# A change to a kernel

A Trainium2 kernel in raw Bass. Each change is traced through the code before it is run; then its result is given, and at the end why.

## The inputs

From the reference program:

~~~python
D_MODEL = 1024
BATCH = 1
SEQ = 256
DEPTH = 1
CHUNK = 64
EPS = 1e-6
NEG_BIG = -1e30
HG_HEADS = 8
HG_DK = 128
HG_DV = 128
HG_QK = HG_HEADS * HG_DK
HG_W = HG_HEADS * HG_DV
ML_HEADS = 4
ML_DQK = 128
ML_DV = 256
ML_CONV = 4
ML_QK = ML_HEADS * ML_DQK
ML_W = ML_HEADS * ML_DV
MB_HEADS = 16
MB_P = 64
MB_GROUPS = 4
MB_N = 128
MB_CONV = 4
MB_W = MB_HEADS * MB_P
MB_CONV_DIM = MB_W + 2 * MB_GROUPS * MB_N
D_FF = 2816
FFN_CONV = 3
N_BRANCH = 3
IN_SPLITS = (HG_QK, HG_QK, HG_W, HG_W,
             2 * ML_QK, ML_W, 2 * ML_HEADS, ML_W,
             MB_W, MB_CONV_DIM, MB_HEADS,
             N_BRANCH * D_MODEL)
N_IN = sum(IN_SPLITS)
DEPTH_2 = 2
GRID_W = 64
CTX_LEN = 256
A_WIDTH = D_MODEL // 4
A_GROUPS = 4
A_GDIM = A_WIDTH // A_GROUPS
CHUNK_2 = 128
B_HEAD_DIM = 64
B_HEADS = (D_MODEL // 2) // B_HEAD_DIM
B_KV_HEADS = B_HEADS // 4
B_WIDTH = B_HEADS * B_HEAD_DIM
WINDOW = 128
BLOCK = 128
C_V_DIM = 64
C_QK_DIM = C_V_DIM // 2
C_HEADS = (D_MODEL // 4) // C_V_DIM
def setup_inputs(seed=0):
    out = dict(first_inputs(seed))
    for name, value in second_inputs(seed + 1).items():
        if name != "x":
            out[name + "_2"] = value
    return out
def setup_inputs(seed=0):
    import zlib
    import numpy as np
    out = dict(_drawn_inputs(seed))
    spreads = {}
    factors = {'hg_norm_g': 3.815,
     'ml_conv_b': 8.0,
     'ml_norm_g': 4.073,
     'mb_conv_b': 4.33,
     'ffn_conv_b': 4.489,
     'b_ada_2': 4.096,
     'norm1_g_2': 8.0,
     'norm2_g_2': 8.0,
     'a_bs_2': 8.0,
     'b_qnorm_2': 8.0,
     'b_knorm_2': 8.0,
     'b_sink_2': 8.0,
     'c_qnorm_2': 8.0,
     'c_knorm_2': 8.0,
     'c_lam_2': 8.0,
     'c_subln_2': 64.0,
     'conv_b_2': 8.0}
    for name, (base, spread) in spreads.items():
        noise = np.random.default_rng([zlib.crc32(name.encode()), seed]).standard_normal(out[name].shape)
        drawn = base * np.exp(spread * noise) if base else spread * noise
        out[name] = jnp.asarray(drawn.astype(out[name].dtype))
    for name, factor in factors.items():
        out[name] = (out[name] * factor).astype(out[name].dtype)
    return out
~~~

## The kernel

This version passes the check below. Parts that the changes do not touch are left out, as marked.

~~~python
from contextlib import ExitStack, contextmanager
import numpy as np
import concourse.bass as bass
from concourse import mybir
F32 = mybir.dt.float32
F32R = mybir.dt.float32r
U8 = mybir.dt.uint8
ALU = mybir.AluOpType
ACT = mybir.ActivationFunctionType
AX = mybir.AxisListType
P = 128
D = 1024
DT = D // P
S = 256
# ... lines 15 to 20 left out
FFT = FF // P
N_ADA = 6 * DT
RING = 3
UNIT = 256
SLOT = DT * UNIT
SLACK = 64
TOKENS_STAND, WIDE, NARROW = 0, 16, 32
FFH = FFT // 2
BANK = 512
LEVELS = [64, 32, 16, 8, 4, 2, 1]
LAYERS = 2
# ... lines 32 to 34 left out
    def __init__(self, handle):
        self.handle, self.base, self.total = handle, 0, 0
    def one(self):
        self.total += 1
        return self.handle, 1
# ... lines 40 to 42 left out
    def at(self, n):
        return self.handle, self.base + n
# ... lines 45 to 53 left out
ROW_RIDES = {"out": (1, 2), "up0": (1, 3, 4, 6, 7, 9), "down0": (0, 2, 3, 5, 6), "up1": (0, 2, 3, 5, 6, 8, 9), "down1": (0, 2, 3, 5)}
assert sum(len(v) for v in ROW_RIDES.values()) == N_ADA * P // UNIT
class Core:
    def __init__(self, nc, ctx):
        self.nc, self.ctx, self.signals = nc, ctx, {}
# ... lines 59 to 61 left out
        self.high = self.sbuf("w_high", [P, 2 * SLOT + SLACK + NARROW], F32R)
        self.mod_gains = self.sbuf("mod_gains", [P, 2, DT, 2])
        self.low = self.sbuf("w_low", [P, 2 * SLOT + SLACK + NARROW], F32R)
        self.high_ready = self.sig("weights_high_ready")
        self.low_ready = {e: self.sig(f"weights_low_ready_{e}") for e in ("pool", "dve")}
        self.stream = []
        self.released = self.sides = 0
        self.taken = 0
    def sbuf(self, name, shape, dt=F32):
        return self.ctx.enter_context(self.nc.sbuf_tensor(name + "_sb", shape, dt))
    def sig(self, name):
        if name not in self.signals:
            self.signals[name] = Signal(self.ctx.enter_context(self.nc.semaphore(name)))
        return self.signals[name]
# ... lines 76 to 98 left out
        lead = (g % 2) * (SLOT + SLACK) + self.stream[c][2]
# ... lines 100 to 108 left out
    def split_low(self, eng, g, by):
        c = self.place(g)
        if c is None or self.stream[c][1] != by:
            return
        for i, piece in enumerate(self.pieces(c)):
            eng.wait_ge(self.high_ready.handle, 2 * g + i + 1)
            at = self.shifted(c, g, piece)
            eng.tensor_tensor(self.low[:, at], self.ring[:, c % RING, piece],
                              self.high[:, at].bitcast(F32), ALU.subtract).then_inc(*self.low_ready[self.stream[c][1]].one())
    def wait_parts(self, pe, g, k, kt):
        if k in (0, (kt + 1) // 2):
            handle, before = self.low_parts(self.place(g))
            pe.wait_ge(handle, before + (1 if k == 0 else 2))
    def release(self, sp, g, side=None):
# ... lines 123 to 133 left out
    def parts(self, g, kt, n):
        at = self.shifted(self.place(g), g, slice(0, kt * n))
        v = lambda t: t[:, at].rearrange("p (k n) -> p k n", k=kt)
        return v(self.high), v(self.low)
def product(nc, out, stationary, moving, start, stop):
    (sh, sl), (mh, ml) = stationary, moving
    nc.tensor.matmul(out, sh, mh, start=start, stop=False)
    nc.tensor.matmul(out, sh, ml, start=False, stop=False)
    return nc.tensor.matmul(out, sl, mh, start=False, stop=stop)
def column_groups(nc, out, stationary, moving, start, stop):
    for c in range(0, P, 32):
        mm = nc.tensor.matmul(out[c:c + 32, :], stationary[:, c:c + 32], moving, start=start, stop=stop, skip_group_check=True,
                              tile_position=(0, c))
# ... lines 147 to 157 left out
    for _ in range(n):
        core.nc.tensor.matmul(columns.rearrange("p (a b) -> p a b", b=P), stationary, moving, start=True, stop=True, skip_group_check=True)
class Modulation:
# ... lines 161 to 164 left out
    def __init__(self, core, cond, select, bias, result, sums):
        self.core, self.cond, self.select, self.bias, self.result, self.sums = core, cond, select, bias, result, sums
        self.taken = 0
        self.multiplied, self.copied, self.summed = (core.sig(n) for n in ("mod_multiplied", "mod_copied", "mod_summed"))
    def multiply(self, pe, n, c):
        core, slot = self.core, self.core.ring[:, c % RING, :].rearrange("p (k n) -> p k n", k=DT)
# ... lines 171 to 182 left out
    def last(self, n):
# ... lines 184 to 189 left out
    def joined(self, g, j):
# ... lines 191 to 193 left out
        core, g = self.core, n // self.TOGETHER
# ... lines 195 to 210 left out
class RowModulation:
    def __init__(self, core, bias, result):
        self.core, self.bias, self.result = core, bias, result
        self.taken = 0
        self.multiplied, self.rows_ready, self.rows_in = (core.sig(n) for n in ("rows_multiplied", "cond_rows_ready", "cond_rows_loaded"))
    def dot(self, dve, n, c):
        core, slot = self.core, self.core.ring[:, c % RING, :].rearrange("p (j k) -> p j k", j=2)
# ... lines 218 to 228 left out
class Stream:
    def __init__(self, s, gain, shift, squares, weights=None, own=True):
        self.s, self.gain, self.shift, self.squares, self.weights, self.own = s, gain, shift, squares, weights, own
        self.cols = slice(s * S, (s + 1) * S)
    def pair(self, p):
        return self.squares[:, p, :].rearrange("p (a b) -> p a b", a=2)
    def v(self, t):
        return self.squares[:, t // 2, t % 2 * S:(t % 2 + 1) * S]
class TokenNorm:
    def __init__(self, core, name, X, H, streams, ident, bank, idle=None, between=(0, 0, 0)):
        self.core, self.X, self.H, self.streams, self.ident, self.bank = core, X, H, streams, ident, bank
        self.idle, self.between = idle, between
        self.n = 2 * len(streams)
        self.tokens = core.norm_tokens[:, (4 if name == "context" else 0):][:, 0:self.n]
        self.squared, self.summed, self.rooted, self.turned, self.spread_out, self.folded = (core.sig(f"{name}_norm_{n}") for n in (
            "squared", "summed", "rooted", "turned", "spread", "folded"))
        self.valued, self.highed, self.lowed = ([core.sig(f"{name}_norm_{n}_{k}") for k in range(len(streams))] for n in (
# ... lines 246 to 251 stand in the diff
        return signal.handle, self.before[id(signal)] + n
    def square(self, act, p):
        for st in self.owners:
            self.core.nc.scalar.activation(st.pair(p), self.X[:, 2 * p:2 * p + 2, st.cols], ACT.Square).then_inc(*self.squared.one())
    def root_table(self, act):
        self.core.nc.scalar.activation(self.tokens, self.core.eps[:, 0:self.n], ACT.Sqrt)
    def fold(self, dve, p):
        if not self.folds or p not in (1, 2):
            return
        dve.wait_ge(*self.at(self.squared, len(self.owners) * (p + 1)))
        if p == 2:
            dve.wait_ge(*self.at(self.folded, len(self.owners)))
        for st in self.owners:
            self.core.nc.vector.tensor_tensor(st.squares[:, 0, :], st.squares[:, 0, :], st.squares[:, p, :], ALU.add)\
                .then_inc(*self.folded.one())
    def sums(self, pe, p):
        core = self.core
# ... lines 269 to 281 left out
        core = self.core
# ... lines 283 to 294 left out
        core = self.core
# ... lines 296 to 300 left out
    def root(self, act, *biases):
        core, per = self.core, self.n // len(biases)
        act.wait_ge(*self.at(self.summed, 1))
        for i, bias in enumerate(biases):
            ins = core.nc.scalar.activation(self.tokens[:, i * per:(i + 1) * per], core.psum[:, self.bank, i * per:(i + 1) * per],
                                            ACT.Sqrt, scale=1.0 / D, bias=bias)
        ins.then_inc(*self.rooted.one())
    def reciprocal(self, dve):
        dve.wait_ge(*self.at(self.rooted, 1))
        self.core.nc.vector.reciprocal(self.tokens, self.tokens).then_inc(*self.turned.one())
    def spread(self, pe):
        core = self.core
        self.fill(1)
        pe.wait_ge(*self.at(self.turned, 1))
        for c in range(self.n):
            mm = core.nc.tensor.matmul(core.psum[:, self.bank, c * P:(c + 1) * P], self.tokens[:, c:c + 1].broadcast_to([P, P]),
                                       self.ident, start=True, stop=True, skip_group_check=True)
        mm.then_inc(*self.spread_out.one())
        self.fill(2)
    def spread_row(self, k):
        return self.core.psum[:, self.bank, k * S:(k + 1) * S]
    def value(self, dve, t, k=0):
        st = self.streams[k]
        if t == 0:
            dve.wait_ge(*self.at(self.spread_out, 1))
        self.core.nc.vector.scalar_tensor_tensor(st.v(t), self.X[:, t, st.cols], st.gain(t), self.spread_row(k), ALU.mult, ALU.mult)\
            .then_inc(*self.valued[k].one())
    def high(self, act, t, k=0):
        st = self.streams[k]
        act.wait_ge(*self.at(self.valued[k], t + 1))
        out = self.H[0][:, t, st.cols]
        if st.shift is None:
            ins = self.core.nc.scalar.activation(out, st.v(t), ACT.Copy)
        else:
            ins = self.core.nc.scalar.activation(out, st.v(t), ACT.Identity, bias=st.shift(t))
        ins.then_inc(*self.highed[k].one())
    def low(self, eng, t, k=0):
        st = self.streams[k]
        eng.wait_ge(*self.at(self.highed[k], t + 1))
        out, high = self.H[1][:, t, st.cols], self.H[0][:, t, st.cols].bitcast(F32)
        if st.shift is None:
            ins = eng.tensor_tensor(out, st.v(t), high, ALU.subtract)
        else:
            ins = eng.scalar_tensor_tensor(out, st.v(t), st.shift(t), high, ALU.add, ALU.subtract)
        ins.then_inc(*self.lowed[k].one())
    def parts(self, dve):
        for t in range(DT + 1):
            for k in range(len(self.streams)):
                if t < DT:
                    self.value(dve, t, k)
                if t >= 1:
                    self.low(dve, t - 1, k)
    def highs(self, act):
        for t in range(DT):
            for k in range(len(self.streams)):
                self.high(act, t, k)
    def operand(self, pe, t):
        for k in range(len(self.streams)):
            pe.wait_ge(*self.at(self.lowed[k], t + 1))
class TwoNorms:
    def __init__(self, first, later, eps):
        self.first, self.later, self.eps = first, later, eps
    def parts(self, dve, residual):
        first, later = self.first, self.later
        first.value(dve, 0)
        for t in range(1, DT + 1):
            if t < DT:
                first.value(dve, t)
# ... lines 369 to 375 stand in the diff
            self.first.high(act, t)
# ... lines 377 to 383 stand in the diff
    def pe(self, pe, n):
        pass
    def act(self, act, n):
        pass
    def dve(self, dve, link, n):
        pass
    def sp(self, sp, t):
        pass
class NormBehind(Hook):
    def __init__(self, norm, written, pairs):
        self.norm, self.written, self.pairs = norm, written, pairs
    def pe(self, pe, n):
        if n - 1 in self.pairs:
            self.norm.sums(pe, self.pairs[n - 1])
    def act(self, act, n):
        if n - 1 in self.pairs:
            p = self.pairs[n - 1]
            if p == DT // 2 - 1:
                self.norm.root_table(act)
            act.wait_ge(*self.written.at(2 * p + 2))
            self.norm.square(act, p)
# ... lines 405 to 410 stand in the diff
    def pe(self, pe, n):
        if 2 <= n < 6:
            self.norm.sums(pe, n - 2)
        if n == 7:
            self.norm.spread(pe)
    def act(self, act, n):
        if n == 1:
            act.wait_ge(self.norm.core.sig("context_ready").handle, 16)
        if 1 <= n < 5:
            self.norm.square(act, n - 1)
        if n == 6:
            self.norm.root(act, self.eps)
        if 9 <= n < 13:
            for t in (2 * n - 18, 2 * n - 17):
                self.norm.high(act, t)
# ... lines 426 to 436 left out
class AttentionAhead(Hook):
    def __init__(self, core, i, adaM, pv, rows=None):
        self.core, self.i, self.adaM, self.pv, self.rows = core, i, adaM, pv, rows
        self.lam_init = 0.8 - 0.6 * float(np.exp(-0.3 * i))
        self.steps = core.sig("lambda_steps")
    def act(self, act, n):
        if n == 2:
            lamc = self.core.lam
            act.wait_ge(*self.steps.at(1))
            self.core.nc.scalar.activation(lamc[:, 0:2], lamc[:, 0:2], ACT.Exp).then_inc(*self.steps.one())
    def dve(self, dve, link, n):
        core, nc, pv, lamc, scratch = self.core, self.core.nc, self.pv, self.core.lam, self.core.lam[:, 4:]
# ... lines 449 to 454 left out
        if n == (1 if self.i == 0 else 6):
            gains = core.mod_gains
            if self.rows:
                dve.wait_ge(*self.rows.multiplied.at(len(ROW_RIDES["down1"])))
# ... lines 459 to 472 left out
class Store(Hook):
    def __init__(self, core, out, X, written):
        self.core, self.out, self.X, self.written, self.stored = core, out, X, written, core.sig("output_stored")
# ... lines 476 to 478 left out
class BranchNorm:
    def __init__(self, core, b, src, gain, gate, roots, per_root, Y):
        self.core, self.b, self.src, self.gain, self.gate, self.roots, self.per, self.Y = core, b, src, gain, gate, roots, per_root, Y
        self.root0 = (0, 4, 6)[b]
        self.squared, self.summed, self.rooted, self.valued, self.high, self.low = (core.sig("branch_" + n) for n in (
            "squared", "summed", "rooted", "valued", "high_ready", "low_ready"))
    def square(self, act, p):
        flat = self.src[:, 2 * p:2 * p + 2, :]
        out = self.core.norm_sq[:, p, :].rearrange("p (a b) -> p a b", a=2)
        self.core.nc.scalar.activation(out, flat, ACT.Square).then_inc(*self.squared.one())
# ... lines 489 to 498 left out
    def root(self, act, r, bank):
        act.wait_ge(*self.summed.at(4 * self.b + (r + 1) * self.per))
        self.core.nc.scalar.activation(self.roots[r], self.core.psum[:, bank, :], ACT.Sqrt, scale=1.0 / (P * self.per),
                                       bias=self.core.eps[:, 0:1]).then_inc(*self.rooted.one())
    def reciprocal(self, dve, link, r):
        dve.wait_ge(*self.rooted.at(self.root0 + r + 1))
        link(self.core.nc.vector.reciprocal(self.roots[r], self.roots[r]))
# ... lines 506 to 526 left out
    at, n = {}, 0
    for name, w in items:
        at[name] = (n, w)
# ... lines 530 to 544 left out
def build(nc, a, out):
    with ExitStack() as ctx:
        core = Core(nc, ctx)
        sb, sig = core.sbuf, core.sig
        par = sb("par", [P, PAR_N])
        con = sb("con", [P, CON_N])
        X = sb("X", [P, DT, 2 * S])
        core.first_gain, core.first_weight = (sb(n, [P, DT])[:, :] for n in ("first_gain", "first_weight"))
        H = tuple(sb(n, [P, DT, 2 * S], F32R) for n in ("h_high", "h_low"))
        core.ones = sb("ones", [P, P])
        core.eps = sb("eps", [P, 4 + LAYERS])
        core.norm_sq = sb("norm_sq", [P, 4, 512])
        core.norm_rt = sb("norm_rt", [P, 2048])
        core.norm_tokens = sb("norm_tokens", [P, 8])
        adaM = [sb(f"modulation{i}", [P, N_ADA, 2]) for i in range(LAYERS)]
# ... lines 560 to 562 left out
        small = sb("small", [P, 64])
        core.gate_columns = sb("gate_columns", [P, ST, 3, MB_H])
        core.lam = sb("lam", [P, 4 + 64])
        def pr(name, i=0, n=1):
            o = PAR_AT[name][0] + i
            return par[:, o:o + n]
# ... lines 569 to 571 left out
        def cn(name, i=0, n=None):
# ... lines 573 to 577 left out
        ident = cn("ident")
        causal = cn("causal")
        stream, counts = core.stream, [0, 0]
# ... lines 581 to 585 left out
        def add(name, idx, low, first, lead, rides=()):
# ... lines 587 to 611 left out
        with nc.Block() as core.block:
# ... lines 613 to 624 left out
            def _(dve):
                nc.vector.memset(core.ones[:, :], 1.0)
                spread = [(1 - 0.8 + 0.6 * float(np.exp(-0.3 * i))) ** -2 for i in range(LAYERS)]
# ... lines 628 to 631 left out
            def arena(name, turned=0):
                with nc.sbuf_tensor(name, [P, HYBRID - turned * BANK], F32) as core.arena:
                    if turned:
                        with nc.sbuf_tensor("turned_" + name, [P, turned, BANK], F32R) as core.turned:
# ... lines 636 to 640 left out
            rows = RowModulation(core, pv("b_ada1", N_ADA), adaM[1])
            norm2 = TokenNorm(core, "second", X, H, [Stream(0, lambda t: pr("norm2", t), None, core.norm_sq)], ident, 3, 7, (3, 3, 6))
            with arena("arena_hybrid"):
                hybrid_block(core, a, X, H, pr, pv, cn, con, view, ident, causal, small, mod, norm2)
            def norms_of(i):
                gains, rt = core.mod_gains, core.norm_rt[:, :].rearrange("p (a b) -> p a b", a=4)
                shift = lambda s_: lambda t: adaM[i][:, t, s_:s_ + 1]
                ctx = Stream(1, lambda t: gains[:, 0, t, 1:2], shift(1), core.norm_sq)
                if i == 0:
# ... lines 650 to 667 stand in the diff
                                                                 adaM[i][:, part * DT + n_, s_:s_ + 1], X[:, n_, s_ * S:(s_ + 1) * S],
                                                                 ALU.mult, ALU.add)
                        return ins
# ... lines 671 to 677 stand in the diff
                    streams = [Stream(s_, lambda t, s_=s_: gains[:, 1, t, s_:s_ + 1], lambda t, s_=s_: adaM[i][:, 3 * DT + t, s_:s_ + 1],
                                      (core.norm_sq, rt)[s_]) for s_ in range(T // S)]
                    if last:
                        norm2 = TokenNorm(core, "second", X, H, streams, ident, 6, 7, (3, 3, 7))
                    else:
                        norm2 = TwoNorms(TokenNorm(core, "second", X, H, streams[:1], ident, 6),
                                         TokenNorm(core, "context", X, H, streams[1:], ident, 7), core.eps[:, 0:1])
                    if side:
                        rows.rows, rows.products = (held.enter_context(nc.sbuf_tensor(n, [P, 2, D], F32)) for n in (
                            "cond_rows", "mod_products"))
                    rest = out_projection(core, a, H, T, *joined, residual(2), norm2, core.eps[:, 0:1], side)
                    if last:
                        store = Store(core, out, X, written)
# ... lines 691 to 702 stand in the diff
def hybrid_block(core, a, X, H, pr, pv, cn, con, view, ident, causal, small, mod, norm2):
    nc, sig, psum = core.nc, core.sig, core.psum
    W8 = DT * S
    flat = lambda t: t.rearrange("p a b -> p (a b)")
    Y = tuple(p[:, :, S:2 * S] for p in H)
# ... lines 708 to 727 left out
    rt = core.norm_rt
# ... lines 729 to 732 left out
    at = 0
# ... lines 734 to 788 left out
        L, bank = levels[n], 3 + i % 4
# ... lines 790 to 808 left out
    def hg_queries(dve, n, h4):
        L = levels[n]
# ... lines 811 to 817 left out
        at, by = blocks(q, h4, half, 1), total(half, h4, 0)
# ... lines 819 to 826 left out
        at = blocks(k, h4, half, 0)
# ... lines 828 to 836 left out
        out, ps = (x.rearrange("p (n c) -> p n c", n=4) for x in (
            spare[:, h4 // 2, h4 % 2 * P:(h4 % 2 + 1) * P], psum[:, 3 + i % 4, 0:P]))
# ... lines 839 to 845 left out
        L, h4, ps = levels[i // GROUPS], i % GROUPS, psum[:, 3 + i % 4, :]
# ... lines 847 to 904 left out
        link = linker(act, sig("act_chain"))
# ... lines 906 to 1005 left out
    tr, trr, cb, cbr = sig("mb_x_turned"), sig("mb_x_read"), sig("mb_cb_ready"), sig("mb_cb_read")
# ... lines 1007 to 1078 left out
        bank = 5 + j % 2
# ... lines 1080 to 1196 left out
            def high(n):
                if n >= 2:
                    act.wait_ge(*done.at(n - 1))
                core.split_high(act, n)
# ... lines 1201 to 1332 left out
            def low(n):
                core.split_low(dve, n, "dve")
# ... lines 1335 to 1389 left out
                    nc.vector.tensor_reduce(mod.select, cn("ident").rearrange("p (g s) -> p s g", g=4)[:, 0:mod.ROWS, :], AX.X, ALU.add)
# ... lines 1391 to 1457 left out
    core.taken = UNITS
def out_projection(core, a, H, T, operand, order, banks, first_use, residual, norm, eps, side):
    nc, units = core.nc, 4
    acc, free = core.sig("proj_acc_ready"), core.sig("proj_bank_free")
    g0 = core.taken
    core.taken += units
    rides = ROW_RIDES["out"] if side else ()
# ... lines 1465 to 1468 left out
    norms = (norm.first, norm.later) if split else (norm,)
    whole = units - 1 if split else units
    bank = lambda i: core.psum[:, banks[i % len(banks)], :]
    with core.phase() as block:
# ... lines 1473 to 1480 left out
        def _(pe):
# ... lines 1482 to 1503 left out
            else:
                n, w = whole, core.parts(g0 + whole, DT, UNIT)
                for s_ in range(2):
                    for j in range(2):
                        i = 2 * n + 2 * s_ + j
                        pe.wait_ge(*free.at(i - len(banks) + 1))
                        for k in range(DT):
                            if s_ == 0 and j == 0:
                                core.wait_parts(pe, g0 + n, k, DT)
# ... lines 1513 to 1516 left out
                        mm.then_inc(*acc.one())
# ... lines 1518 to 1520 left out
        def _(act):
            for n in range(units):
                if n >= 1:
                    act.wait_ge(*acc.at(2 * n))
                core.split_high(act, g0 + n + 1)
                if side and n == 0:
                    act.wait_ge(side.rows_in.handle, 16)
                    core.nc.scalar.activation(side.rows[:, :, :], side.rows[:, :, :], ACT.Silu).then_inc(*side.rows_ready.one())
                if n >= 1:
                    act.wait_ge(*free.at(2 * n))
# ... lines 1531 to 1533 left out
            act.wait_ge(*free.at(2 * units))
# ... lines 1535 to 1541 left out
        def _(dve):
            for n in range(units):
# ... lines 1544 to 1548 left out
                for i in (2 * n, 2 * n + 1):
                    dve.wait_ge(*acc.at(i + 1))
                    residual(i, bank(i), (0,) if n == whole else None).then_inc(*free.one())
            if split:
                dve.wait_ge(*acc.at(2 * units + 1))
                residual(2 * units - 2, bank(2 * units), (1,)).then_inc(*free.one())
            norms[0].reciprocal(dve)
    def last_residual(dve):
# ... lines 1557 to 1563 stand in the diff
    with (nc.sbuf_tensor(f"u_high{tag}", [P, n, T], F32R) as uh, nc.sbuf_tensor(f"u_low{tag}", [P, n, T], F32R) as ul,
          nc.sbuf_tensor(f"u_filtered{tag}", [P, 4, T], F32) as tmp):
        def conv3(link, ch, o, ps):
            t = o.rearrange("p (s t) -> p s t", s=seg)
            pp = ps[:, 0:T].rearrange("p (s t) -> p s t", s=seg)
# ... lines 1569 to 1571 left out
                link(nc.vector.scalar_tensor_tensor(a, b, cw(k, ch), a, ALU.mult, ALU.add))
        for p, first in enumerate(range(0, FFT, n)):
            up(core, H, T, first, n, lambda ch: (cw(lead, ch), cb(ch)), conv3, tmp, uh, ul, None if p else norm,
               up_banks, first_use, done_before, side, ROW_RIDES[f"up{p}"] if side else (), rest)
            free = core.sig("up_bank_free")
# ... lines 1577 to 1588 stand in the diff
        m0 = side.taken
        side.taken += len(rides)
    acc, free = core.sig("up_acc_ready"), core.sig("up_bank_free")
    tap, filt, sil, prod, hi, lo = (core.sig(n) for n in (
        "up_first_tap", "up_filtered", "up_silu_ready", "up_product_ready", "up_high_ready", "up_low_ready"))
    g0 = core.taken
    core.taken += n_units
    split = isinstance(norm, TwoNorms)
    def bank(i):
        return psum[:, banks[i % len(banks)], :]
    with core.phase() as block:
# ... lines 1600 to 1603 left out
        def _(pe):
            for n in range(n_units):
                w = core.parts(g0 + n, DT, UNIT)
                together = norm is not None and n == 0
                if together and split:
                    for j in range(2):
                        for handle, value in first_use.get(banks[j], ()):
                            pe.wait_ge(handle, value)
                    for s_, each in enumerate((norm.first, norm.later)):
                        cols = slice(s_ * S, (s_ + 1) * S)
                        for k in range(DT):
                            if s_ == 0:
                                core.wait_parts(pe, g0, k, DT)
                            each.operand(pe, k)
                            for j in range(2):
                                mm = product(nc, bank(j)[:, cols], [p[:, k, j * P:(j + 1) * P] for p in w],
# ... lines 1620 to 1628 stand in the diff
                    k, j = (a_ // 2, a_ % 2) if together else (a_ % DT, a_ // DT)
                    i = 2 * n + j
                    if k == 0 and i >= len(banks):
                        pe.wait_ge(*free.at(i - len(banks) + 1))
                    elif k == 0:
                        for handle, value in first_use.get(banks[i], ()):
                            pe.wait_ge(handle, value)
                    if j == 0:
                        core.wait_parts(pe, g0 + n, k, DT)
# ... lines 1638 to 1641 left out
                    if k == DT - 1:
                        mm.then_inc(*acc.one())
        @block.vector
        def _(dve):
# ... lines 1646 to 1651 left out
            def convolve(n, j):
# ... lines 1653 to 1655 left out
                dve.sem_inc(*free.one())
# ... lines 1657 to 1674 left out
        def _(act):
            def first_tap(n, j):
                i = 2 * n + j
                w, b = lead_tap(first + n + FFT * j)
                act.wait_ge(*acc.at(i + 1))
# ... lines 1680 to 1685 left out
            def first_weights():
                act.wait_ge(*done_before.at(0))
# ... lines 1688 to 1694 left out
            for n in range(n_units + 1):
# ... lines 1696 to 1705 left out
                if n:
                    act.wait_ge(*prod.at(n))
                    nc.scalar.activation(uh[:, n - 1, :], tmp[:, 2 * ((n - 1) % 2), :], ACT.Copy).then_inc(*hi.one())
        @block.gpsimd
        def _(pool):
            for n in range(n_units):
# ... lines 1712 to 1718 stand in the diff
    units = per * DT
    kept = per * FFH
    g0 = core.taken
    core.taken += units
# ... lines 1723 to 1726 left out
    def bank(t):
        return psum[:, banks[t % len(banks)], :]
    with core.phase() as block:
# ... lines 1730 to 1736 left out
        def _(pe):
            for n in range(units):
                t, h = n // per, n % per
                w = core.parts(g0 + n, FFH, P)
                if h == 0 and t >= len(banks):
                    pe.wait_ge(*free.at(t - len(banks) + 1))
# ... lines 1743 to 1748 stand in the diff
                        pe.wait_ge(*lo.at(FFH * h + k + 1 - kept))
                    mm = product(nc, bank(t)[:, 0:T], [p[:, k, :] for p in w], [p[:, FFH * h + k, 0:T] for p in u],
                                 h == 0 and k == 0, h == per - 1 and k == FFH - 1)
                mm.then_inc(*(acc if h == per - 1 else past).one())
# ... lines 1753 to 1757 left out
        def _(act):
            for n in range(units):
# ... lines 1760 to 1762 left out
                elif n:
                    act.wait_ge(*acc.at(t))
# ... lines 1765 to 1774 left out
        def _(dve):
            link = linker(dve, core.sig("dve_chain"))
            for n in range(units):
                t, h = n // per, n % per
                if n == 0:
                    core.split_low(dve, g0 + 1, "dve")
                if n in rides:
                    side.dot(dve, m0 + rides.index(n), core.place(g0 + n) + 1)
                if n:
# ... lines 1784 to 1793 stand in the diff
    NT, NQ = 4, 2 if last else 4
    T = NQ * P
    ORDER = (6, 5, 7, 4, 2, 3, 1, 0)
    if last:
# ... lines 1798 to 1805 left out
    g0 = core.taken
    core.taken += len(ORDER)
    NC = 4 * NQ
    GAP = 3 if last else 2
    B0 = NC + GAP
    units = [("C", t, h) for t in range(NQ) for h in range(4)] + [None] * GAP + [("B", t, h) for t in range(NQ) for h in range(4)]
# ... lines 1812 to 1820 left out
    at = 0
# ... lines 1822 to 1852 left out
    E = core.norm_rt[:, :].rearrange("p (u g k) -> p u g k", u=2, g=2)
# ... lines 1854 to 1870 left out
        return sum(1 for u, _ in HU[:s] if u in SQUARED)
# ... lines 1872 to 1899 left out
    with core.phase() as block:
# ... lines 1901 to 1907 left out
        def _(pe):
# ... lines 1909 to 1995 left out
            def side_use(n, tokens):
                what, j = SIDE[n]
                bank = side_bank(n)
# ... lines 1999 to 2025 left out
            def between(s, q):
# ... lines 2027 to 2032 left out
                        second_part(st)
                if s == slot_c + 2 and q == 3:
                    turn_c()
                if (s, q) == ((NS - 1, 0) if last else (NS - 2, 3)):
# ... lines 2037 to 2044 stand in the diff
                w = core.parts(g0 + g, DT, UNIT)
                if s >= 2:
                    pe.wait_ge(*act_read.at(s - 1))
                else:
                    pe.wait_ge(*banks_read[s])
                x_first = s == min(x for x, hu in enumerate(HU) if hu[1] == 0)
                c_first = last and s == 0
                by_part = x_first or c_first
                for a_ in range(2 * DT):
                    k, e = (a_ // 2, a_ % 2) if by_part else (a_ % DT, a_ // DT)
                    t = 2 * half + e
# ... lines 2056 to 2068 stand in the diff
                first_part(st)
                second_part(st)
                if st == TAIL[-2]:
                    for n in range(6, len(SIDE)):
                        side_use(n, range(0, NQ - 1))
# ... lines 2074 to 2076 left out
        def _(act):
# ... lines 2078 to 2106 left out
            def high(g):
                if g >= 2:
                    act.wait_ge(*done.at(LAST[g - 2] + 1))
                core.split_high(act, g0 + g)
# ... lines 2111 to 2154 left out
                        nc.scalar.activation(tot[:, t, :], tot[:, t, :], ACT.Exp).then_inc(*snk_exp.one())
            def side_read(n):
                what, j = SIDE[n]
                if what == "cat":
                    act.wait_ge(*su.at(n + 1))
# ... lines 2160 to 2170 stand in the diff
                for t in range(DT):
                    norm.high(act, t)
            for s in range(NS + 1):
                if s >= 1:
# ... lines 2175 to 2190 left out
                if s == slot_b + 1:
                    act.wait_ge(*reduced.at(squares_before(slot_b + 1)))
                    nc.scalar.activation(ssq[:, 0:NQ, :], ssq[:, 0:NQ, :], ACT.Sqrt, bias=core.eps[:, 2:3])
                    nc.scalar.activation(ssk, ssk, ACT.Sqrt, scale=1.0 / 64, bias=core.eps[:, 0:1]).then_inc(*root_b.one())
                if s == slot_c + 1:
                    act.wait_ge(*reduced.at(squares_before(slot_c + 1)))
                    nc.scalar.activation(sscq[:, 0:NQ, :], sscq[:, 0:NQ, :], ACT.Sqrt, bias=core.eps[:, 3:4])
                    nc.scalar.activation(ssck, ssck, ACT.Sqrt, scale=1.0 / 32, bias=core.eps[:, 0:1]).then_inc(*root_c.one())
            for st in TAIL:
                step(st)
                if st == TAIL[2]:
# ... lines 2202 to 2205 left out
                    nc.scalar.activation(subs[:, 0:NQ, :], subs[:, 0:NQ, :], ACT.Sqrt, scale=1.0 / (64 * (1 - lam_init) ** 2),
                                         bias=core.eps[:, 4 + i:5 + i]).then_inc(*sub_s.one())
# ... lines 2208 to 2210 left out
        def _(dve):
# ... lines 2212 to 2298 left out
            def mix(u):
# ... lines 2300 to 2306 left out
                a_ = E[:, u % 2, 0, 0:nk]
                nc.vector.scalar_tensor_tensor(a_, E[:, u % 2, 1, 0:nk], cmix[:, t, h:h + 1], a_, ALU.mult, ALU.add).then_inc(*mixed.one())
# ... lines 2309 to 2349 left out
            def side_read(n):
                what, j = SIDE[n]
                if what == "mix":
                    dve.wait_ge(*su.at(n + 1))
                    for e in range(2):
                        g = 2 * j + e
                        ps = psum[:, n % 2, e * NQ * 64:(e + 1) * NQ * 64].rearrange("p (t c) -> p t c", t=NQ)
                        u_ = zau[:, 0:NQ, g * 64:(g + 1) * 64]
                        ins = nc.vector.scalar_tensor_tensor(u_, ps, pr(f"a_bs{i}", g), u_, ALU.add, ALU.mult)
                    ins.then_inc(*su_read.one())
                if what == "cat":
# ... lines 2361 to 2382 stand in the diff
            for s in range(NS + 1):
                steps = steps_in(s)
                if s >= 1:
                    prepare(s - 1)
# ... lines 2387 to 2420 left out
    banks = (2, 3, 4, 5, 0, 1)
    reads = {b: [exr.at(0)] for b in (2, 3)} | {b: [su_read.at(0)] for b in (4, 5, 0, 1)}
    order = [j for what, j in SIDE if what == "cat"]
    def joined(pe, k):
# ... lines 2425 to 2455 left out
def units_of(w, cols=UNIT):
    w = np.asarray(w)
    w = w.reshape(-1, w.shape[-2], w.shape[-1])
    L, K, N = w.shape
# ... lines 2460 to 2477 left out
    rows = lambda v: np.broadcast_to(np.asarray(v).reshape(1, -1), (P, np.asarray(v).size))
# ... lines 2479 to 2525 left out
~~~

## The check

Each version is built for the chip and then run in the instruction-level simulator with its race detector on. The run must end, and the outputs must be finite and agree with the reference within bounds. A version can fail by a data race, a semaphore race, a deadlock, NaN or inf, wrong values, a read of memory that it has not written, or a refusal by the build. The simulator fills memory that was never written with NaN and refuses most reads of bytes that still belong to an earlier tile.

## Change 1, to the kernel above

~~~diff
--- before.py
+++ after.py
@@ -246,6 +246,8 @@
             "valued", "high_ready", "low_ready"))
         self.owners = [st for st in streams if st.own]
         self.folds = all(st.own for st in streams)
+        self.begin()
+    def begin(self):
         self.before = {id(x): x.total for x in [self.squared, self.summed, self.rooted, self.turned, self.spread_out, self.folded]
                        + self.valued + self.highed + self.lowed}
     def at(self, signal, n):
@@ -369,7 +371,8 @@
             first.low(dve, t - 1)
             if t == 2:
                 residual(dve)
-        later.reciprocal(dve)
+            if t == 5:
+                later.reciprocal(dve)
         later.parts(dve)
     def highs(self, act, residual_written, between):
         for t in range(DT):
@@ -377,7 +380,8 @@
             if t == 1:
                 act.wait_ge(*residual_written)
                 self.later.square(act, DT // 2 - 1)
-        self.later.root(act, self.eps)
+            if t == 3:
+                self.later.root(act, self.eps)
         between()
         self.later.highs(act)
 class Hook:
@@ -405,6 +409,24 @@
     def dve(self, dve, link, n):
         if n - 1 in self.pairs:
             self.norm.fold(dve, self.pairs[n - 1])
+class NormsBehind(Hook):
+    def __init__(self, norms, written):
+        self.norms, self.written = norms, written
+    def act(self, act, n):
+        first, later = self.norms.first, self.norms.later
+        if n in (2, 4, 6):
+            act.wait_ge(*self.written.at(n))
+            first.square(act, n // 2 - 1)
+            later.square(act, n // 2 - 1)
+        if n == DT:
+            first.root_table(act)
+            act.wait_ge(*self.written.at(DT))
+            first.square(act, DT // 2 - 1)
+            first.root(act, self.norms.eps)
+    def dve(self, dve, link, n):
+        if n in (4, 6):
+            self.norms.first.fold(dve, n // 2 - 1)
+            self.norms.later.fold(dve, n // 2 - 1)
 class ContextAhead(Hook):
     def __init__(self, norm, eps):
         self.norm, self.eps = norm, eps
@@ -650,18 +672,21 @@
                     own = Stream(0, lambda t: core.first_gain[:, t:t + 1], shift(0), rt, core.first_weight)
                     return (TokenNorm(core, "stream", X, H, [own, Stream(0, None, None, rt, own=False)], ident, 6),
                             TokenNorm(core, "context", X, H, [ctx], ident, 7))
-                return TokenNorm(core, "stream", X, H, [ctx, Stream(0, lambda t: gains[:, 0, t, 0:1], shift(0), rt)], ident, 6, 7, (4, 3, 7)), None
+                own = Stream(0, lambda t: gains[:, 0, t, 0:1], shift(0), rt)
+                return TwoNorms(TokenNorm(core, "context", X, H, [ctx], ident, 6), TokenNorm(core, "stream", X, H, [own], ident, 7),
+                                core.eps[:, 0:1]), None
             written = sig("proj_bank_free")
             xnorm, cnorm = norms_of(0)
+            remaining = None
             feed_forward(core, "1", X, H, S, norm2, lambda k, t: pr("ff_w", k * 44 + t), lambda t: pr("ff_b", t), 2,
-                         lambda i, ps: nc.vector.tensor_tensor(X[:, i, 0:S], ps[:, 0:S], X[:, i, 0:S], ALU.add),
+                         lambda i, ps, only=None: nc.vector.tensor_tensor(X[:, i, 0:S], ps[:, 0:S], X[:, i, 0:S], ALU.add),
                          (4, 5, 6, 0, 1, 2, 7, 3), {}, sig("unit_done"), (2, 3, 4, 5, 0, 1),
                          [[NormBehind(xnorm, written, {4 * p + 3: p for p in range(4)}), ContextAhead(cnorm, core.eps[:, 0:1]),
                            AttentionAhead(core, 0, adaM[0], pv)]])
             for i in range(LAYERS):
                 last = i == LAYERS - 1
                 T = S if last else 2 * S
-                def residual(part):
+                def residual(part, i=i):
                     def f(n_, ps, only=None):
                         for s_ in only or range(T // S):
                             ins = nc.vector.scalar_tensor_tensor(X[:, n_, s_ * S:(s_ + 1) * S], ps[:, s_ * S:(s_ + 1) * S],
@@ -671,7 +696,7 @@
                     return f
                 side = None if last else rows
                 with arena(f"arena_attention{i}", 10):
-                    joined = attention_layer(core, a, i, X, H, pr, pv, cn, view, ident, small, adaM[i], xnorm,
+                    joined = attention_layer(core, a, i, X, H, pr, pv, cn, view, ident, small, adaM[i], xnorm, remaining,
                                              [written.at(n) for n in (-3, -2)])
                 with ExitStack() as held:
                     gains, rt = core.mod_gains, core.norm_rt[:, :].rearrange("p (a b) -> p a b", a=4)
@@ -691,12 +716,12 @@
                         hooks = [[store]]
                     else:
                         xnorm, _ = norms_of(i + 1)
-                        hooks = [[], [NormBehind(xnorm, written, {2 * p + 1: p for p in range(4)}), AttentionAhead(core, i + 1, adaM[i + 1], pv, rows)]]
-                    feed_forward(core, f"2_{i}", X, H, T, norm2, lambda k, t: pr(f"cw{i}", k * 44 + t), lambda t: pr(f"cb{i}", t), 1, residual(5),
+                        hooks = [[], [NormsBehind(xnorm, written), AttentionAhead(core, i + 1, adaM[i + 1], pv, rows)]]
+                    remaining = feed_forward(core, f"2_{i}", X, H, T, norm2, lambda k, t: pr(f"cw{i}", k * 44 + t), lambda t: pr(f"cb{i}", t), 1, residual(5),
                                  (2, 3, 4, 5, 0, 1, 7, 6) if last else (0, 1, 2, 3, 4, 5, 7, 6),
                                  {b: [written.at(n)] for b, n in (((2, -1), (3, 0), (4, -5), (5, -4), (0, -3), (1, -2)) if last else
                                                                   ((0, -4), (1, -3), (2, -2), (3, -1), (4, 0), (5, 1)))},
-                                 sig("proj_acc_ready"), (2, 3, 4, 5, 0, 1), hooks, side, rest)
+                                 sig("proj_acc_ready"), (2, 3, 4, 5, 0, 1), hooks, side, rest, None if last else xnorm)
             @core.block.sync
             def _(sp):
                 sp.wait_ge(store.stored.handle, 16 * DT)
@@ -1557,7 +1582,7 @@
         dve.wait_ge(*acc.at(0))
         residual(2 * units - 1, bank(2 * units + 1), (1,)).then_inc(*free.one())
     return last_residual, free
-def feed_forward(core, tag, X, H, T, norm, cw, cb, lead, residual, up_banks, first_use, done_before, down_banks, hooks, side=None, rest=None):
+def feed_forward(core, tag, X, H, T, norm, cw, cb, lead, residual, up_banks, first_use, done_before, down_banks, hooks, side=None, rest=None, following=None):
     nc = core.nc
     seg = T // S
     n = FFT if seg == 1 else FFH
@@ -1577,12 +1602,16 @@
             tiles = 2 * n
             last = {b: max(i for i in range(tiles) if up_banks[i % len(up_banks)] == b) for b in up_banks}
             first_use = {b: [free.at(last[b] + 1 - tiles)] for b in up_banks}
-            down(core, (uh, ul), T, seg == 1, down_banks, first_use, residual, hooks[p], side,
-                 ROW_RIDES[f"down{p}"] if side else ())
+            if p and following:
+                following.first.begin()
+                following.later.begin()
+            remaining = down(core, (uh, ul), T, seg == 1, down_banks, first_use, residual, hooks[p], side,
+                             ROW_RIDES[f"down{p}"] if side else (), following if p else None)
             written = core.sig("proj_bank_free")
             lastd = {b: max(i for i in range(DT) if down_banks[i % len(down_banks)] == b) for b in down_banks}
             first_use = {b: [written.at(lastd[b] + 1 - DT)] for b in down_banks}
             done_before = core.sig("proj_acc_ready")
+        return remaining
 def up(core, H, T, first, n_units, lead_tap, conv3, tmp, uh, ul, norm, banks, first_use, done_before, side=None, rides=(), rest=None):
     nc, psum = core.nc, core.psum
     if side:
@@ -1620,9 +1649,9 @@
                                              [p[:, k, cols] for p in H], k == 0, k == DT - 1)
                                 if s_ and k == DT - 1:
                                     mm.then_inc(*acc.one())
-                            if s_ == 0 and k == 4:
+                            if s_ == 0 and k == 2:
                                 norm.later.sums(pe, DT // 2 - 1)
-                            if s_ == 0 and k == 6:
+                            if s_ == 0 and k == 5:
                                 norm.later.spread(pe)
                     continue
                 for a_ in range(2 * DT):
@@ -1712,7 +1741,7 @@
                 pool.wait_ge(*hi.at(n + 1))
                 nc.gpsimd.tensor_tensor(ul[:, n, :], tmp[:, 2 * (n % 2), :], uh[:, n, :].bitcast(F32), ALU.subtract)\
                     .then_inc(*lo.one())
-def down(core, u, T, both, banks, first_use, residual, hooks, side, rides):
+def down(core, u, T, both, banks, first_use, residual, hooks, side, rides, norms=None):
     nc, psum = core.nc, core.psum
     acc, free, past, lo = (core.sig(n) for n in ("proj_acc_ready", "proj_bank_free", "proj_first_half_done", "up_low_ready"))
     per = 2 if both else 1
@@ -1743,6 +1772,21 @@
                 elif h == 0:
                     for handle, value in first_use.get(banks[t], ()):
                         pe.wait_ge(handle, value)
+                if norms and n == units - 1:
+                    for i, s_ in ((t, 1), (t + 1, 0)):
+                        if s_ == 0:
+                            pe.wait_ge(*free.at(i - len(banks) + 1))
+                        for k in range(FFH):
+                            if s_ == 1:
+                                core.wait_parts(pe, g0 + n, k, FFH)
+                            mm = product(nc, bank(i)[:, s_ * S:(s_ + 1) * S], [p[:, k, :] for p in w],
+                                         [p[:, k, s_ * S:(s_ + 1) * S] for p in u], k == 0, k == FFH - 1)
+                            if s_ == 0 and k == 5:
+                                norms.first.sums(pe, DT // 2 - 1)
+                            if s_ == 0 and k == 9:
+                                norms.first.spread(pe)
+                        mm.then_inc(*acc.one())
+                    continue
                 for k in range(FFH):
                     core.wait_parts(pe, g0 + n, k, FFH)
                     if t == 0:
@@ -1784,10 +1828,14 @@
                     core.split_low(dve, g0 + n + 1, "dve")
                 if h == per - 1:
                     dve.wait_ge(*acc.at(t + 1))
-                    residual(t, bank(t)).then_inc(*free.one())
+                    residual(t, bank(t), (1,) if norms and n == units - 1 else None).then_inc(*free.one())
                 for hook in hooks:
                     hook.dve(dve, link, n)
-def attention_layer(core, a, i, X, H, pr, pv, cn, view, ident, small, adaM, norm, banks_read):
+    def last_residual(dve):
+        dve.wait_ge(*acc.at(0))
+        residual(DT - 1, bank(DT), (0,)).then_inc(*free.one())
+    return last_residual, free
+def attention_layer(core, a, i, X, H, pr, pv, cn, view, ident, small, adaM, norm, remaining, banks_read):
     nc, sig, psum = core.nc, core.sig, core.psum
     last = i == LAYERS - 1
     lam_init = 0.8 - 0.6 * float(np.exp(-0.3 * i))
@@ -2037,8 +2085,6 @@
                     turn_b(0)
                 if s == NS - 1 and q == 1:
                     turn_b(1)
-            if last:
-                norm.spread(pe)
             for s in range(NS):
                 w_, half = HU[s]
                 g = ORDER.index(w_)
@@ -2056,13 +2102,18 @@
                     if s == FIRST[g] and e == 0:
                         core.wait_parts(pe, g0 + g, k, DT)
                     if e == 0 and x_first:
-                        pe.wait_ge(*norm.at(norm.lowed[1 if last else 0], k + 1))
+                        own = norm.later if last else norm
+                        pe.wait_ge(*own.at(own.lowed[0], k + 1))
                     if e == 0 and c_first:
-                        pe.wait_ge(*norm.at(norm.lowed[0], k + 1))
+                        norm.first.operand(pe, k)
                     mm = product(nc, psum[:, s % 2, e * S:(e + 1) * S], [p[:, k, t * P:(t + 1) * P] for p in H],
                                  [p[:, k, :] for p in w], k == 0 and not (by_part and e), k == DT - 1 and not (by_part and e == 0))
                     if a_ == 2 * DT - 1:
                         mm.then_inc(*done.one())
+                    if c_first and a_ == 5:
+                        norm.later.sums(pe, DT // 2 - 1)
+                    if c_first and a_ == 11:
+                        norm.later.spread(pe)
                     if a_ % (DT // 2) == DT // 2 - 1:
                         between(s, a_ // (DT // 2))
             for st in TAIL:
@@ -2160,11 +2211,7 @@
                     nc.scalar.activation(H[0][:, j, 0:T], psum[:, side_bank(n), 0:T], ACT.Copy).then_inc(*cat_high.one())
             cat_high = sig("cat_high")
             if last:
-                norm.root(act, core.eps[:, 0:1])
-                high(1)
-                for k in range(2):
-                    for t in range(DT):
-                        norm.high(act, t, k)
+                norm.highs(act, remaining[1].at(1), lambda: high(1))
             else:
                 norm.root(act, core.eps[:, 1:2], core.eps[:, 0:1])
                 high(1)
@@ -2361,22 +2408,20 @@
                     dve.wait_ge(*cat_high.at(n - 1))
                     nc.vector.tensor_tensor(H[1][:, j, 0:T], psum[:, side_bank(n), 0:T], H[0][:, j, 0:T].bitcast(F32), ALU.subtract)\
                         .then_inc(*su_read.one())
-            norm.reciprocal(dve)
+            if last:
+                norm.first.reciprocal(dve)
+                norm.parts(dve, remaining[0])
+            else:
+                norm.reciprocal(dve)
             nc.vector.memset(bv1[:, :, :, 64:65], 1.0).then_inc(*ones_r.one())
             nc.vector.tensor_scalar(nsink, pr(f"sink{i}", 0, 8), -1.0, None, ALU.mult)
-            def parts(k):
+            core.split_low(dve, g0 + 1, "dve")
+            if not last:
                 for t in range(DT + 1):
                     if t < DT:
-                        norm.value(dve, t, k)
+                        norm.value(dve, t)
                     if t >= 1:
-                        norm.low(dve, t - 1, k)
-            if last:
-                parts(0)
-                core.split_low(dve, g0 + 1, "dve")
-                parts(1)
-            else:
-                core.split_low(dve, g0 + 1, "dve")
-                parts(0)
+                        norm.low(dve, t - 1)
                 for t in range(DT):
                     ins = nc.vector.scalar_tensor_tensor(X[:, t, 0:S], X[:, t, 0:S], pr("final", t), norm.spread_row(1), ALU.mult, ALU.mult)
                 ins.then_inc(*final_done.one())
~~~

### Trace

1. Hunks in order.
- `begin()`: recomputes `before` for a norm's signals.
- `TwoNorms.parts`/`highs`: `later.reciprocal` moves to t=5, `later.root` to t=3.
- `NormsBehind`: squares into `norm_sq` (context) and `norm_rt` (stream), with folds; no `pe`.
- `norms_of(1)`: a `TwoNorms`, context on bank 6, stream on bank 7.
- `residual(part, i=i)`, the lambda's `only=None`, `remaining` passed on.
- `feed_forward`: `following`, two `begin()` calls, a return value.
- `up`: `later.sums` at k=2, `later.spread` at k=5.
- `down`: last unit split into context (bank(7)) and own (bank(8)); `last_residual`.
- `attention_layer`: spread removed from its start, waits on `later`/`first`, sums at a_=5, spread at a_=11; ACT uses `highs`; DVE uses `norm.parts`, memset and `split_low` moved.

2. `begin()`. The layer 1 norm is built before `feed_forward`, and the `up` in between uses the names "context" and "second". "context" is also the name of that `norm2.later`, so totals grow after construction. `if p and following:` calls `begin()` just before the second `down`, after both `up` phases are emitted. Every `at` of the new norm is called later, from the hooks on. Stale counts are excluded.

3. Split unit in `down`. Layer 0 has T=512, seg=2, per=1, units=8. Banks (2,3,4,5,0,1): t=0..7 use 2,3,4,5,0,1,2,3. At n=7, PE waits `free.at(2)` (bank 3, last read for t=1). Context goes to bank 3 columns 256:512. Own goes to bank(8)=4 columns 0:256 after `free.at(3)`, which is t=2's read of bank 4. Each group has its own start and stop. Weight waits occur at k=0 and k=6 in the first pass; the second pass reads the same parts. `acc` ends at 9 for the phase.

4. Does the `continue` lose something? It skips `mm.then_inc(...)`, replaced by two increments, and lines among 1753-1757, which are left out. `NormsBehind` and `AttentionAhead` define no `pe`, so a hook call there would do nothing.

5. DVE in `down`: n=7 waits `acc.at(8)` and calls `residual(7, bank(7), (1,))`, giving `free`=8. `last_residual` runs in the next phase: `acc.at(0)` is the base, 9, if bases advance at phase end, the convention `out_projection` already uses. It adds bank 4 columns 0:256 into X tile 7 columns 0:256 and makes `free` base+1. `remaining[1].at(1)` matches. Late binding: i is bound by `i=i`; T changes, but `only` is (0,), a non-empty tuple, so `range(T // S)` is not evaluated.

6. `banks_read` is `written.at(-3)`, `written.at(-2)`, evaluated with 8 frees in the phase: the 5th and 6th, t=4 and t=5, banks 0 and 1. Still right, since the ninth free is emitted afterwards.

7. `NormsBehind` counts. ACT n=2,4,6 waits `written.at(n)` and squares tiles n-2 and n-1, both complete. DVE n=4: fold p=1 waits squared 2; n=6: p=2 waits squared 3 and folded 1. ACT n=8 (the old hook also used n=8 for pair 3) waits `written.at(8)`; context columns of tiles 6 and 7 are complete. `later` pair 3 is squared in `highs` after `remaining[1].at(1)`, so tile 7's own columns are complete too.

8. Are `sums` calls for p=0..2 missing? The old hook made all four and the new path makes only p=3. Lines 269-281 are left out. `fold` gathers pairs 1 and 2 into `squares[:, 0, :]`. The printed `up` uses only p=3 for `later`, but lines of `out_projection` that might call others are left out. This cannot be closed fully; folding leaves pairs 0 and 3 to be summed, which fits a single call.

9. Waiting cycle at the end of `down`. PE at s_=0, k=5: `first.sums` needs squared 4, from ACT n=8, from `free` 8, from `acc` 8, which PE incremented before. ACT `first.root` waits summed: supplied. PE at k=9: `first.spread` waits turned, from `norm.first.reciprocal(dve)` in the attention phase. Could a phase barrier block this? `core.phase` is left out, but `first_use`, `done_before` and `banks_read` all wait on an earlier phase's signals, which would be redundant behind a full barrier. On DVE the reciprocal needs only rooted. Then PE spreads, finishes k=10 and makes `acc` 9, before `last_residual` needs it. No cycle appears.

10. `TwoNorms` in the attention phase. DVE: value 0; t=1 value 1, low 0; t=2 value 2, low 1, residual; t=3 value 3, low 2. ACT: high 0, high 1, wait residual, square, high 2, high 3, root. PE a_=5 is k=2: lowed 3 comes from low 2, needing only high 2. Sums then needs the square, already issued, and releases root. DVE t=4 needs high 3; t=5 does low 4, needing high 4 after root, then the reciprocal. PE a_=11 is k=5: lowed 6 is DVE t=6, after the reciprocal. Spread proceeds, k=6,7 follow, and `later.parts` gets spread_out. `up` has sums at k=2 and spread at k=5: the same arithmetic, no cycle.

11. Low of unit g0+1 now comes after all `later.parts`. These need the spread inside s=0 and `later.highs`, which follow `high(1)`; `high(1)` has no `done` wait. Nothing in `later` waits for s=1, so the delay is harmless to progress.

12. Slot reuse: `high(1)` overwrites the high slot of `down`'s unit 7. It follows `later.root`, which waits summed, which PE issues after `acc` 9 and after squares dependent on it. `split_low` follows `last_residual`'s wait for 9 on DVE. Both reuses are covered.

13. The attention arena may reuse the bytes of `u_high`/`u_low`, which the own pass still reads while attention starts. The memset of `bv1` formerly stood behind the reciprocal; the new reciprocal no longer implies those reads are over. The memset now stands after `norm.parts(dve, remaining[0])`, whose `acc.at(0)` does. Early ACT and DVE writes otherwise go to H, norm buffers and X. SP starts in this phase are left out.

14. PSUM banks. The Trainium skill's PSUM page says any two engines on one bank and quadrant at once collide. Bank 6 and 7 reads by `up` end before `down`'s t=3: bank 5's last tile is 21 of 22, so PE waits `free.at(0)`. Bank 7 in attention is read by root and value; PE's `pe.wait_ge(*own.at(own.lowed[0], k + 1))` follows all values before score work on own tokens. Bank 4 is read before the free that `later.sums` depends on. Other uses of bank 7 are in left-out lines.

15. Spread rows: each norm has n=2, writing columns 0:256, read by `spread_row(0)`. The only `spread_row(1)` use is under `if not last`, where the norm still has two streams. Tokens: context at 4:6, stream at 0:2, disjoint.

16. Weighing: no printed line produces a failure. The riskiest new access is the own half of tile 7 crossing the phase, closed by `dve.wait_ge(*acc.at(0))` and `remaining[1].at(1)`. Residual doubt lies in `sums`, the phase's form and SP starts in left-out lines. The forecast is a pass.

Verdict before the run: it passes the check (chance of passing: 76 in 100).

### Result

The version passed the check. It also gave the right result on a Trainium2 chip.

## Why change 1 passed

A near version failed with a data race:

~~~text
RaceCondition: Single-core race (core 0)
WRITE(arena_attention1) without proper synchronization with prior op READ(u_high2_0) which is PE instruction #9667, but this WRITE is only synchronized with PE instructions through #9664.
Prior Instruction I-16275 :  PE Matmult out=[dt.float32@acc_psum_set+2048:[[4096, 128], [1, 256]]] in=[dt.float32r@u_high2_0_set+3072:[[5632, 128], [1, 256]], dt.float32r@w_low_sb_set+2896:[[4192, 128], [1, 128]]] start_tensor_calc=False stop_tensor_calc=False tile_size=(128, 128) tile_position=(0, 0) 
Current Instruction I-18102 : DVE Memset out=[dt.float32@arena_attention1_set+6720:[[12160, 128], [65, 8]]] mode=Const constant=1065353216  update:S[ones_ready]++1
~~~

From that version to this one:

~~~diff
--- before.py
+++ after.py
@@ -687,5 +687,5 @@
                 last = i == LAYERS - 1
                 T = S if last else 2 * S
-                def residual(part):
+                def residual(part, i=i):
                     def f(n_, ps, only=None):
                         for s_ in only or range(T // S):
@@ -2409,19 +2409,18 @@
                     nc.vector.tensor_tensor(H[1][:, j, 0:T], psum[:, side_bank(n), 0:T], H[0][:, j, 0:T].bitcast(F32), ALU.subtract)\
                         .then_inc(*su_read.one())
-            (norm.first if last else norm).reciprocal(dve)
+            if last:
+                norm.first.reciprocal(dve)
+                norm.parts(dve, remaining[0])
+            else:
+                norm.reciprocal(dve)
             nc.vector.memset(bv1[:, :, :, 64:65], 1.0).then_inc(*ones_r.one())
             nc.vector.tensor_scalar(nsink, pr(f"sink{i}", 0, 8), -1.0, None, ALU.mult)
-            def parts(k):
+            core.split_low(dve, g0 + 1, "dve")
+            if not last:
                 for t in range(DT + 1):
                     if t < DT:
-                        norm.value(dve, t, k)
+                        norm.value(dve, t)
                     if t >= 1:
-                        norm.low(dve, t - 1, k)
-            if last:
-                norm.parts(dve, remaining[0])
-                core.split_low(dve, g0 + 1, "dve")
-            else:
-                core.split_low(dve, g0 + 1, "dve")
-                parts(0)
+                        norm.low(dve, t - 1)
                 for t in range(DT):
                     ins = nc.vector.scalar_tensor_tensor(X[:, t, 0:S], X[:, t, 0:S], pr("final", t), norm.spread_row(1), ALU.mult, ALU.mult)
~~~

The change lets the attention phase start on DVE while PE still runs the own-token half of the previous `down`'s last tile, reading `u`. The arena can occupy the bytes of `u_high2_0`, so an early DVE write into it is the weak place.

In the kernel before the change, `norm.reciprocal(dve)` waited on roots needing the square behind `act.wait_ge(*self.written.at(2 * p + 2))`. That came after every `down` product. DVE had itself also waited, at n = 7 in `down`, on `dve.wait_ge(*acc.at(t + 1))`; that count now marks only the context half. Now `norm.first` needs only the context half, and PE issues its sums at `k == 5` of the own half. Its reciprocal therefore implies nothing about later products.

The near version put the `bv1` memset directly after that reciprocal. The message names the pair: I-16275, reading `u_high2_0` at offset 3072, which is k = 6 (3072/512), into PSUM offset 2048, bank 4, against I-18102, the memset. DVE was synchronised through #9664, likely the sums, while the read is #9667, the third matmul of `product` at k = 6.

Here `norm.parts(dve, remaining[0])` precedes the memset. Its `dve.wait_ge(*acc.at(0))` needs the increment on the last own product. The rule comes from the message: a write must be synchronised with earlier reads of those bytes. The code supplies the wait. The other differing line, `def residual(part, i=i):`, has no part in this race: it keeps the deferred `last_residual` on layer 0's `adaM` after the loop has moved on to i = 1.

The trace in hindsight. The forecast was right, and by the right cause. Step 13 decided it: it saw that the reciprocal no longer covers the `u` reads and that the memset stands behind the residual's wait. Steps 8, 9, 13 and 14 rested partly on left-out lines: the body of `sums`, the form of `core.phase`, the SP starts, and other uses of bank 7. Step 9's view that no full barrier stands between phases was an inference from waits that a barrier would make redundant; the near message supports it, since a full barrier would have ordered the memset after the read of `u_high2_0`. The simulator run settles those doubts for the race detector, and the chip run separately gave a right result.

To carry over. When a change lets the next phase begin before the last products of the previous one, take each early write into reused memory and check which wait before it still implies the final read. A wait that once did so may now cover only half the work.
